# A change to a kernel

A Trainium2 kernel in raw Bass. Each change is traced through the code before it is run; then its result is given, and at the end why.

## The inputs

From the reference program:

~~~python
D_MODEL = 1024
BATCH = 1
SEQ = 1024
DEPTH = 1
CHUNK = 64
EPS = 1e-6
SSM_HEADS = 16
SSM_HEAD_DIM = 64
SSM_D_INNER = SSM_HEADS * SSM_HEAD_DIM
SSM_GROUPS = 2
SSM_STATE = 128
SSM_CONV = 4
SSM_XBC = SSM_D_INNER + 2 * SSM_GROUPS * SSM_STATE
GDN_HEADS = 8
GDN_DK = 128
GDN_DV = 128
GDN_KEY = GDN_HEADS * GDN_DK
GDN_VAL = GDN_HEADS * GDN_DV
GDN_CONV = 4
GDN_QKV = 2 * GDN_KEY + GDN_VAL
D_FF = 4 * D_MODEL
FFN_CONV = 3
PLE_DIM = 256
IN_SIZES = (SSM_D_INNER, SSM_XBC, SSM_HEADS, GDN_QKV, GDN_VAL, GDN_HEADS, GDN_HEADS, 2 * D_MODEL)
IN_SPLITS = tuple(sum(IN_SIZES[:j + 1]) for j in range(len(IN_SIZES) - 1))
D_IN = sum(IN_SIZES)
kernel_name = 'hybrid_ssd_deltanet_parallel_gated_block'
~~~

The reference program's inputs, by name, type and shape:

~~~text
x: float32 [1, 1024, 1024]
p: float32 [1, 1, 1024, 256]
g_mix_pre: float32 [1, 1024]
w_in: float32 [1, 1024, 8736]
conv_ssm_w: float32 [1, 4, 1536]
conv_ssm_b: float32 [1, 1536]
ssm_dt_bias: float32 [1, 16]
ssm_a_log: float32 [1, 16]
ssm_d: float32 [1, 16]
ssm_norm_g: float32 [1, 1024]
conv_gdn_w: float32 [1, 4, 3072]
gdn_dt_bias: float32 [1, 8]
gdn_a_log: float32 [1, 8]
gdn_norm_g: float32 [1, 128]
w_br_ssm: float32 [1, 1024, 1024]
w_br_gdn: float32 [1, 1024, 1024]
w_out: float32 [1, 1024, 1024]
g_mix_post: float32 [1, 1024]
g_ffn_pre: float32 [1, 1024]
w_ffn_gate: float32 [1, 1024, 4096]
w_ffn_up: float32 [1, 1024, 4096]
conv_ffn_w: float32 [1, 3, 4096]
conv_ffn_b: float32 [1, 4096]
w_ffn_down: float32 [1, 4096, 1024]
g_ffn_post: float32 [1, 1024]
w_ple_gate: float32 [1, 1024, 1024]
w_ple_proj: float32 [1, 256, 1024]
g_ple_post: float32 [1, 1024]
~~~

## The kernel

This version passes the check below. Parts that the changes do not touch are left out, as marked.

~~~python
import numpy as np
import concourse.bass as bass
from concourse import mybir
from concourse.alu_op_type import AluOpType as ALU
from contextlib import ExitStack
D_MODEL, SEQ = 1024, 1024
P = 128
KD = D_MODEL // P
NCH = SEQ // P
SSM_HEADS, SSM_HEAD_DIM, SSM_GROUPS = 16, 64, 2
HPG = SSM_HEADS // SSM_GROUPS
GDN_HEADS, GDN_DK = 8, 128
# ... lines 13 to 29 left out
def hybrid_block_kernel(nc, x, p, g_mix_pre, w_in, conv_ssm_w, conv_ssm_b, ssm_dt_bias, ssm_a_log, ssm_d, ssm_norm_g,
# ... lines 31 to 51 left out
    def sem(name):
        return ctx.enter_context(nc.semaphore(name))
    ident = sb("ident", [P, P])
    ones = sb("ones", [P, P])
# ... lines 56 to 75 left out
    ps = ctx.enter_context(nc.psum_tensor("ps", [P, 8, 512], f32))
    def buf(b):
        return ps[:, 2 * b:2 * b + 2, :].rearrange("p a n -> p (a n)")
# ... lines 79 to 145 left out
    sqs = sb("sqs", [P, KD, P], f32, ph2)
# ... lines 147 to 152 left out
    bs = sb("bs", [P, 2 * SSM_GROUPS, P], f32, ph2)
# ... lines 154 to 167 left out
    yrs = sqs[:, 0:SSM_GROUPS, :]
# ... lines 169 to 192 left out
    spill_c = spill.rearrange("j q t -> q j t")
    def weights_k(w):
        return w.rearrange("l (k q) n -> q (l k) n", q=P)
    consts_done = sem("consts_done")
    params_in = sem("params_in")
    hv_in = sem("hv_in")
    hv_done = sem("hv_done")
    x_in = [sem(f"x_in{i}") for i in range(4)]
    grow_in, d_in = sem("grow_in"), sem("d_in")
    x_sq, x_mean, x_fac, h_row = sem("x_sq"), sem("x_mean"), sem("x_fac"), sem("h_row")
    p_in = sem("p_in")
    xt_kept = sem("xt_kept")
    small_in = sem("small_in")
    raw_in = [sem(f"raw_in{i}") for i in range(2)]
    unit_begun = sem("unit_begun")
    pool_met, dve_met = sem("pool_met"), sem("dve_met")
    split_done = sem("split_done")
    tile_done = [sem(f"tile_done{i}") for i in range(NBUF)]
    tile_free = [sem(f"tile_free{i}") for i in range(NBUF)]
    pads_done = sem("pads_done")
    norm_rs = sem("norm_rs")
    norm_h = sem("norm_h")
    hi_done = sem("hi_done")
    lo_done = sem("lo_done")
    head_act = sem("head_act")
    head_dve = sem("head_dve")
    tm_dve = sem("tm_dve")
    tm_act = sem("tm_act")
    cum_kept = sem("cum_kept")
    conv_step = sem("conv_step")
    conv_out = sem("conv_out")
    spilled = [sem(f"spilled{i}") for i in range(2)]
    a_in = sem("a_in")
    a_dn, a_dq = ([sem(f"{n}{i}") for i in range(2)] for n in ("a_dn", "a_dq"))
    a_sq, a_sum, a_rs, a_qk, a_vt, a_bv, a_gram, a_seg, a_exp, a_gd, a_kt, a_kd = (
        sem(n) for n in ("a_sq", "a_sum", "a_rs", "a_qk", "a_vt", "a_bv", "a_gram", "a_seg", "a_exp", "a_gd", "a_kt", "a_kd"))
    kept_qk, kept_bk = sem("kept_qk"), sem("kept_bk")
    kept_d, kept_n = ([sem(f"{n}{i}") for i in range(2)] for n in ("kept_d", "kept_n"))
    blocks_in, sub_step, d_kept, tm_kept = sem("blocks_in"), sem("sub_step"), sem("d_kept"), sem("tm_kept")
    in_xbc, in_qk, in_bv, in_kd, in_mq, in_dec, in_z, in_g, in_nt, in_d = (
        sem(n) for n in ("in_xbc", "in_qk", "in_bv", "in_kd", "in_mq", "in_dec", "in_z", "in_g", "in_nt", "in_d"))
    ys_kept, yg_kept = sem("ys_kept"), sem("yg_kept")
    zeroed, seg_done, xd_ready, xcd_ready, s_ssm_dec, s_gdn_dec = (
        sem(n) for n in ("zeroed", "seg_done", "xd_ready", "xcd_ready", "s_ssm_dec", "s_gdn_dec"))
    r_done, h_done, xt_done, sc_done, ks_done, qs_done, off_done, vn_done, ds_done, o_done, diag_done, st_done, yt_done, \
        yssq_done, ot_done = (
            sem(n) for n in ("r_done", "h_done", "xt_done", "sc_done", "ks_done", "qs_done", "off_done", "vn_done", "ds_done",
# ... lines 240 to 245 stand in the diff
    y_c = y_cm.rearrange("j q t -> q j t")
    nb_c = nb_dram.rearrange("(c h b) (j i) -> c h b j i", h=GDN_HEADS, b=4, j=32)
    d_c = d_dram.rearrange("(c h b) (i j) -> c h b i j", h=2 * GDN_HEADS, b=4, i=32)
    d_rows = d_dram.rearrange("(m c k r) e -> m c k r e", m=2, c=4, k=2)
    N_CONST, N_PARAM_DMA = 15, 12
    def branch_weights(which, n):
        return weights_k((w_br_ssm, w_br_gdn)[which])[:, :, n * 256:(n + 1) * 256]
    y_in, mg_in, res_in, res4_in, out_kept = (
        [sem(f"{n}{i}") for i in range(2)] for n in ("y_in", "mg_in", "res_in", "res4_in", "out_kept"))
    p4_in, x1_kept = sem("p4_in"), sem("x1_kept")
    gated, mixed, acc_done, x1_step, x2_step, e_done, fin_step = (
        sem(n) for n in ("gated", "mixed", "acc_done", "x1_step", "x2_step", "e_done", "fin_step"))
    late_sum, late_ln = sem("late_sum"), sem("late_ln")
    sq_done, gelu_done, f_hi_done, p_hi_done, fconv, f_lo_done, p_lo_done = (
        sem(n) for n in ("sq_done", "gelu_done", "f_hi_done", "p_hi_done", "fconv", "f_lo_done", "p_lo_done"))
    block = ctx.enter_context(nc.Block())
    U_SMALL, U_PROJ = 0, 1
    O_XT = [0, 1, 2, 3, 18, 19, 22, 23]
    O_H = [4, 5, 6, 7, 10, 11, 14, 15]
    O_SMALL, O_XBC0 = 8, 9
    O_P, O_PAR = [26, 27], 30
    O_XBC = 33
    H_SLOTS = [(0, 0), (0, 1), (1, 0), (1, 1)]
    UNUSED = {0: 6, 1: 6, 3: 1}
    O_QKV = O_XBC + XBC_T
    O_TM = O_QKV + 16
    O_QKV1 = O_TM + 2
    O_CUM = O_QKV1 + 4
    O_QKV2 = O_CUM + 3
    O_A = O_QKV2 + 4
    MG_PLAIN = 3
    MG_MIX = MG_T - MG_PLAIN
    O_MG = O_A + 32
    O_MIX = O_MG + MG_PLAIN
    O_BRS = O_MIX + NBUF * MG_MIX
    U_BRS = 1 + N_SPILL
    U_A, U_MG, U_MIX = 1 + J_Z, 1 + J_MG, 1 + J_MG + MG_PLAIN
    def xbc_use(o0, n):
        return O_XBC0 if (o0, n) == (O_XBC, 0) else o0 + n
    PROJ = [("ssm", COL_XBC, 4, J_XS, O_XBC), ("ssm", COL_XBC + 4 * P, XBC_T - 4, J_XS + 4, O_XBC + 4),
            ("gdn", COL_QKV, 16, J_Q, O_QKV), ("gdn", COL_QKV + 16 * P, 4, J_V, O_QKV1),
            ("gdn", COL_QKV + 20 * P, 4, J_V + 4, O_QKV2)]
    A_BUF = O_A % NBUF
    assert A_BUF == 2
    def a_use(m):
        return A_BUF + m % 2, O_A // NBUF + m // 2
    def used_ahead(o, b):
# ... lines 293 to 310 left out
    def wait_buffer(eng, o0, n=0, it=None, per=0):
        b, c = uses(o0, n, it, per)
        if it is not None or c > 0:
            eng.wait_ge(tile_free[b], c)
        return b
# ... lines 316 to 329 left out
    def split_unit(pool, u0, n, it=None, per=0, k=KD):
# ... lines 331 to 349 left out
        nc.gpsimd.tensor_scalar(hi, raw, 1.0, 0.0, ALU.mult, ALU.add).then_inc(split_done, 1)
        pool.wait_ge(split_done, 2 * u + 1 if it is None else it * (2 * per) + (2 * u + 1))
        nc.gpsimd.tensor_tensor(lo, raw, hi.bitcast(f32), ALU.subtract).then_inc(split_done, 1)
    def pe_steps(pe, u, b, ks, mov, lo_from=None, begin=True):
        slot = u % 2
        for k in ks:
# ... lines 356 to 358 left out
            for half in range(2):
                o = ps[:, 2 * b + half, :]
                c = slice(half * 512, half * 512 + 512)
                first = nc.tensor.matmul(o, wh, mov[0][:, k, c], start=(k == 0), stop=False)
                if k == 0 and half == 0:
                    first.then_inc(unit_begun, 1)
                nc.tensor.matmul(o, wh, mov[1][:, k, c], start=False, stop=False)
                last = nc.tensor.matmul(o, wl, mov[0][:, k, c], start=False, stop=(k == KD - 1))
        if ks[-1] == KD - 1:
            last.then_inc(tile_done[b], 1)
    def pe_unit(pe, u0, o0, n, it=None, per=0, mov=None, ready=None, per_o=None):
# ... lines 370 to 372 left out
        pe_steps(pe, u, b, range(KD), mov, ready[1] if ready else None)
        return b
    def token_mean_by_dve(dve, stats, c, squares, n):
        ss, ms, inv, rs = stats
        dve.wait_ge(x_sq, squares)
        nc.vector.tensor_scalar(ms[:, c], ss[:, c], 1.0 / D_MODEL, EPS, ALU.mult, ALU.add).then_inc(x_mean, 1)
        dve.wait_ge(x_mean, n + 1)
        nc.vector.reciprocal(inv[:, c], ms[:, c]).then_inc(x_mean, 1)
    def token_refine_by_dve(dve, stats, c, factors, n):
# ... lines 382 to 387 left out
        nc.vector.tensor_scalar(inv[:, c], inv[:, c], -0.5, 1.5, ALU.mult, ALU.add).then_inc(x_mean, 1)
# ... lines 389 to 395 left out
    def head_softplus(dve):
# ... lines 397 to 403 left out
        then(v.tensor_scalar(r[2], r[1], 2.0, None, ALU.add))
# ... lines 405 to 408 left out
        for odd in (13, 11, 9, 7, 5, 3):
            then(v.scalar_tensor_tensor(out=r[1], in0=r[1], scalar=1.0 / odd, in1=r[3], op0=ALU.add, op1=ALU.mult))
        then(v.scalar_tensor_tensor(out=r[1], in0=r[1], scalar=1.0, in1=r[2], op0=ALU.add, op1=ALU.mult))
        then(v.tensor_scalar(r[0], r[0], 0.0, None, ALU.max))
        then(v.scalar_tensor_tensor(out=r[1], in0=r[1], scalar=2.0, in1=r[0], op0=ALU.mult, op1=ALU.add))
        assert step[0] == HEAD_SP
        dve.wait_ge(hv_done, 2)
        then(v.tensor_scalar(r[2], r[1], hv[:, 3:4], None, ALU.mult))
        assert step[0] == HEAD_L
    def by_chunk(ap):
        return ap.rearrange("p (c r) -> p c r", c=NCH)
    def tm_sources(dve):
        v = nc.vector
        dve.wait_ge(xt_kept, 48)
        b = wait_tile(dve, O_TM, 0)
        v.tensor_copy(tmh[:, :, TM_DT, :], by_chunk(buf(b))).then_inc(tile_free[b], 1)
        b = wait_tile(dve, O_TM, 1)
        v.tensor_copy(hrow[:, 0, :], buf(b)).then_inc(tile_free[b], 1)
        v.memset(hrow[:, 3, :], 0.0).then_inc(tm_dve, 1)
        dve.wait_ge(tile_free[b], uses(O_TM, 1)[1] + 1)
        dve.wait_ge(tm_dve, 1)
        v.tensor_copy(by_chunk(hrow[:, 3, :])[:, :, ROW_U:ROW_U + GDN_HEADS],
                      by_chunk(hrow[:, 0, :])[:, :, ROW_B:ROW_B + GDN_HEADS]).then_inc(tm_dve, 1)
    def tm_sums(dve):
        v = nc.vector
        b = wait_tile(dve, O_CUM, 0)
        v.tensor_copy(tmh[:, :, TM_CUM, :], by_chunk(buf(b))).then_inc(tile_free[b], 1)
        b = wait_tile(dve, O_CUM, 1)
        v.tensor_copy(hrow[:, 1, :], buf(b)).then_inc(tile_free[b], 1)
        b = wait_tile(dve, O_CUM, 2)
        v.tensor_copy(hrow[:, 2, :], buf(b)).then_inc(tile_free[b], 1)
        for i in (0, 2):
            b, c = uses(O_CUM, i)
            dve.wait_ge(tile_free[b], c + 1)
        v.tensor_tensor(tmh[:, :, TM_WD, :], by_chunk(hrow[:, 2, :]), tmh[:, :, TM_CUM, :], ALU.subtract).then_inc(tm_dve, 1)
    HA = GDN_HEADS // 2
    def bank(i, n=1):
        return ps[:, i:i + n, :].rearrange("p a n -> p (a n)")
    def heads_of(batch):
        return slice(batch * HA, batch * HA + HA)
    def wide(ap, n):
        return ap.unsqueeze(2).broadcast_to([P, ap.shape[1], n])
    GIVEN = {
        "sp": (a_in, a_dn[0], a_dn[1], a_dq[0], a_dq[1], in_xbc, in_qk, in_bv, in_kd, in_mq, in_dec, in_z, in_g, in_nt, in_d),
        "pool": (a_seg, seg_done, xd_ready, xcd_ready, s_ssm_dec, s_gdn_dec),
        "pe": (a_sum, a_gram, a_vt, a_kt, r_done, h_done, xt_done, sc_done, ks_done, qs_done, off_done, vn_done, ds_done, o_done,
               diag_done, st_done, yt_done, yssq_done, ot_done),
        "act": (a_sq, a_rs, a_exp, kept_qk, kept_bk, kept_d[0], kept_d[1], kept_n[0], kept_n[1],
                r_copied, bs_copied, dec_exp, vn_copied, osq_done, ysq_done, orst_done, yrs_done, ys_kept, yg_kept),
        "dve": (a_qk, a_bv, a_gd, a_kd, x_scaled, m_ready, x_step, r_step, qs_scaled, y_sum, s_gdn_new, o_sum, s_ssm_new, o_ssq,
                y_mid, o_normed, y_out, yg_out),
    }
    def give(eng, name):
        for s in GIVEN[name]:
            eng.sem_inc(s, 1)
    def after(eng, s, count):
        eng.wait_ge(s, count + 1)
    def tokens(c):
        return slice(c * P, c * P + P)
    def head_cols(c, at, n):
        return tmc[:, c, at:at + n]
    def flat(ap):
        return ap.rearrange("p h t -> p (h t)")
    def ready_to_mix(eng):
        a_ended(eng)
        for s in (kept_qk, kept_bk):
            after(eng, s, 16 * NCH)
        for i in range(2):
            after(eng, kept_d[i], 16 * NCH // 2)
            after(eng, kept_n[i], 64 * NCH // 2)
    def inverse_kept(eng):
        eng.wait_ge(d_kept, 2 * 16 * 8)
    def sp_mixer(sp):
        def block_load(m):
            if m < MG_T // 2:
                load_block(sp, w_in_k[:, :, COL_MG + 2 * P * m:COL_MG + 2 * P * m + 2 * P], (U_MG + 1) // 2, m)
            else:
                load_block(sp, branch_weights(0, m - MG_T // 2), (U_MG + 1) // 2, m)
        def load_qk(c):
            after(sp, ks_done, c * 2)
            after(sp, qs_done, c * 2)
            sp.dma_start(flat(qk[:, :, :]), gdn_in[c, 0]).then_inc(in_qk, 16)
        def load_bv(c):
            after(sp, r_step, c * 4)
            sp.dma_start(flat(bv[:, :, :]), gdn_in[c, 2, :, 0:1024]).then_inc(in_bv, 16)
        def load_xbc(c):
            after(sp, off_done, c)
            after(sp, xd_ready, c)
            after(sp, sc_done, c)
            sp.dma_start(xbc[:, :, :], spill_c[:, 0:XBC_T, tokens(c)]).then_inc(in_xbc, 16)
        def load_kd(c):
            after(sp, ds_done, c * 2)
            sp.dma_start(flat(kdec[:, :, :]), gdn_in[c, 2, :, 1024:2048]).then_inc(in_kd, 16)
        def load_mq(c):
            after(sp, o_done, c * 2)
            sp.dma_start(flat(mq[:, :, :]), gdn_in[c, 1, :, 0:1024]).then_inc(in_mq, 16)
        def load_dec(c):
            after(sp, diag_done, c * 2)
            sp.dma_start(dec[:, :, :], cum_rows[ROW_DT:ROW_DT + SSM_HEADS, tokens(c)].unsqueeze(0).broadcast_to([P, SSM_HEADS, P])
                         ).then_inc(in_dec, 16)
        def load_z(c):
            after(sp, y_mid, c * 2)
# ... lines 511 to 559 left out
    def pool_mixer(pool):
# ... lines 561 to 563 left out
        def decays(c):
# ... lines 565 to 568 left out
            g.tensor_tensor(dec[:, :, :], dec[:, :, :], m_incl[:, :].unsqueeze(1).broadcast_to([P, SSM_HEADS, P]), ALU.add
# ... lines 570 to 616 left out
    def pe_mixer(pe):
        t = nc.tensor
        PA, PB, PC = 2, 4, 6
        mov = (act_hi, act_lo)
        at = [0]
        def gemm(steps):
            for _ in range(steps):
# ... lines 624 to 627 left out
                pe_steps(pe, U_MIX + w, 0, range(k, k + 1), mov)
                at[0] += 1
        def by_head(pair, batch, lhs, rhs_of, done):
            for h in range(HA):
                hh = batch * HA + h
                last = t.matmul(bank(pair + batch)[:, h * P:(h + 1) * P], lhs(hh), rhs_of(hh), start=True, stop=True)
# ... lines 634 to 645 left out
        def x_rows_of(c):
            after(pe, in_xbc, c * 16 + 16)
            for k in range(KD):
                last = t.transpose(bank(PC, 2)[:, k * P:(k + 1) * P], xbc[:, k, :], ident[:, :])
            last.then_inc(xt_done, 1)
        def scores(c):
            for g in range(SSM_GROUPS):
                t.transpose(bank(PA)[:, g * P:(g + 1) * P], xbc[:, KD + g, :], ident[:, :])
            for g in range(SSM_GROUPS):
                last = t.matmul(bank(PA)[:, (2 + g) * P:(3 + g) * P], xbc[:, KD + g, :], xbc[:, KD + 2 + g, :], start=True, stop=True)
            last.then_inc(sc_done, 1)
        def diag(c, g):
            for i in range(HPG):
                h = g * HPG + i
                last = t.matmul(bank(PB, 2)[:, i * P:(i + 1) * P], dec[:, h, :],
# ... lines 661 to 664 left out
        def main(c, more):
# ... lines 666 to 670 left out
                by_head(PA, batch, lambda h: qk[:, 8 + h, :], lambda h: s_gdn[:, h, :], ks_done)
            after(pe, x_step, c * 6 + 6)
            for batch in range(2):
                by_head(PB, batch, lambda h: qk[:, h, :], lambda h: s_gdn[:, h, :], qs_done)
            after(pe, s_ssm_new, c)
            after(pe, yg_out, c)
            after(pe, x_scaled, c + 1)
            for g in range(SSM_GROUPS):
                last = t.matmul(bank(PC + g), xbc[:, KD + 2 + g, :], of_group(s_ssm, g), start=True, stop=True)
            last.then_inc(off_done, 1)
            gemm(steps[0])
            for batch in range(2):
                after(pe, r_step, c * 4 + (2 * batch + 2))
                by_head(PA, batch, lambda h: xinv[:, h, :], lambda h: rhs[:, h, :], vn_done)
            after(pe, m_ready, c * 2 + 2)
            after(pe, qs_scaled, c * 2 + 2)
            diag(c, 0)
            gemm(steps[1])
            after(pe, y_sum, c * 3 + 2)
            diag(c, 1)
            after(pe, in_kd, c * 16 + 16)
            for batch in range(2):
                after(pe, vn_copied, c * 2 + (batch + 1))
                by_head(PC, batch, lambda h: kdec[:, h, :], lambda h: rhs[:, h, :], ds_done)
            after(pe, in_mq, c * 16 + 16)
            for batch in range(2):
                by_head(PA, batch, lambda h: mq[:, h, :], lambda h: rhs[:, h, :], o_done)
            gemm(steps[2])
            after(pe, xcd_ready, c + 1)
            after(pe, s_gdn_new, c * 2 + 2)
            for g in range(SSM_GROUPS):
                last = t.matmul(bank(PC + g), bs[:, g, :], of_group(xcd, g), start=True, stop=True)
            last.then_inc(st_done, 1)
            after(pe, y_sum, c * 3 + 3)
            if more:
                invert_r(c + 1)
            after(pe, o_sum, c * 2 + 2)
            for k in range(KD):
                last = t.transpose(bank(PA, 2)[:, k * P:(k + 1) * P], ysum[:, k * P:(k + 1) * P], ident[:, :])
            last.then_inc(yt_done, 1)
            gemm(steps[3])
            after(pe, s_ssm_new, c + 1)
            if more:
                x_rows_of(c + 1)
                invert_h(c + 1, 0)
                after(pe, y_mid, c * 2 + 1)
                scores(c + 1)
# ... lines 718 to 727 stand in the diff
            gemm(steps[5])
            if more:
                invert_h(c + 1, 2)
            after(pe, o_normed, c + 1)
            after(pe, yrs_done, c * 2 + 1)
            for h in range(GDN_HEADS):
                last = t.transpose(bank(PC, 2)[:, h * P:(h + 1) * P], qs[:, h, :], ident[:, :])
            last.then_inc(ot_done, 1)
            gemm(steps[6])
        ready_to_mix(pe)
        pe.wait_ge(zeroed, 4)
        for b in range(1, NBUF):
            pe.wait_ge(tile_free[b], used_ahead(O_MIX, b))
        gemm(KD)
        invert_r(0)
        gemm(2)
        x_rows_of(0)
        invert_h(0, 0)
        gemm(2)
        scores(0)
        invert_h(0, 1)
        gemm(2)
        invert_h(0, 2)
        gemm(2)
        for c in range(NCH):
            main(c, c < NCH - 1)
        gemm(KD)
        assert at[0] == KD * MG_MIX
        for b in range(1, NBUF):
            pe.sem_inc(tile_done[b], MG_MIX)
    def act_mixer(act):
        a = nc.scalar.activation
        PA, PB, PC = 2, 4, 6
        def mg_evict(w):
            j = J_MG + MG_PLAIN + w
            count = used_ahead(O_MIX, 0) + w
            act.wait_ge(spilled[0], uses_spilled(J_MG + MG_PLAIN, 0) + 16 * w)
            act.wait_ge(tile_done[0], count + 1)
            a(ring_b[:, 0, :], buf(0), ACT.Sigmoid).then_inc(tile_free[0], 1)
            act.wait_ge(tile_free[0], count + 1)
            act.dma_start(spill[j], ring_b[:, 0, :]).then_inc(spilled[0], 16)
        def copy_r(c):
            for batch in range(2):
                after(act, r_done, c * 2 + batch + 1)
                after(act, h_done, c * 6)
                a(flat(rinv[:, heads_of(batch), :]), bank(PB + batch), ACT.Copy).then_inc(r_copied, 1)
        def copy_bs(c):
# ... lines 775 to 777 left out
            a(flat(bs[:, :, :]), bank(PA), ACT.Copy).then_inc(bs_copied, 1)
# ... lines 779 to 781 left out
        def main(c, more):
            for batch in range(2):
                after(act, vn_done, c * 2 + (batch + 1))
                a(flat(rhs[:, heads_of(batch), :]), bank(PA + batch), ACT.Copy).then_inc(vn_copied, 1)
# ... lines 786 to 788 left out
            after(act, y_out, c)
            a(sqs[:, :, :], qs[:, :, :], ACT.Square).then_inc(osq_done, 1)
            if more:
# ... lines 792 to 794 left out
            after(act, y_mid, c * 2 + 2)
            after(act, o_ssq, c + 1)
            a(sqs[:, :, :], yssm[:, :, :], ACT.Square).then_inc(ysq_done, 1)
            if more:
                copy_bs(c + 1)
            after(act, o_normed, c)
# ... lines 801 to 803 left out
            a(f, bank(PC)[:, 0:2 * P], ACT.Ln, scale=1.0 / 512, bias=eps_t[:, 0:1]).then_inc(yrs_done, 1)
# ... lines 805 to 808 left out
            if more:
                exp_dec(c + 1)
            after(act, y_out, c + 1)
            act.dma_start(y_c[:, 0:KD, tokens(c)], yssm[:, :, :]).then_inc(ys_kept, 16)
            after(act, yg_out, c + 1)
# ... lines 814 to 834 left out
        after(act, yg_out, NCH)
        for b in range(1, NBUF):
            act.sem_inc(tile_free[b], MG_MIX)
    def dve_mixer(dve):
        v = nc.vector
        PA, PB, PC = 2, 4, 6
# ... lines 841 to 843 left out
        def scale_x(c):
# ... lines 845 to 847 left out
            v.tensor_tensor(xc[:, :, :], hd(bank(PC, 2)), wide(head_cols(c, DT_D, SSM_HEADS), SSM_HEAD_DIM),
                            ALU.mult).then_inc(x_scaled, 1)
        def invert_x(c, nth):
            for batch in range(2):
# ... lines 852 to 855 left out
                v.tensor_tensor(xinv[:, h, :], hd(bank(PB + batch), HA), dd[:, 8 + h.start:8 + h.stop, :], ALU.add).then_inc(x_step, 1)
        def mix_scores(c):
            after(dve, dec_exp, c + 1)
            after(dve, bs_copied, c + 1)
            for g in range(SSM_GROUPS):
                s = bs[:, 2 + g, :].unsqueeze(1).broadcast_to([P, HPG, P])
                v.tensor_tensor(dec[:, g * HPG:(g + 1) * HPG, :], dec[:, g * HPG:(g + 1) * HPG, :], s, ALU.mult).then_inc(m_ready, 1)
        def add_diag(c, g):
            after(dve, diag_done, c * 2 + (g + 1))
            own = bank(PB, 2).rearrange("p (q b d) -> p q b d", q=HPG // 2, b=4)[:, :, 0:4:3, :]
            yg = ysum[:, g * 512:g * 512 + 512].rearrange("p (q b d) -> p q b d", q=HPG // 2, b=2)
            v.tensor_tensor(yg, own, yg, ALU.add).then_inc(y_sum, 1)
        def main(c, more):
            after(dve, in_bv, c * 16 + 16)
            after(dve, o_done, c * 2)
            for batch in range(2):
                h = heads_of(batch)
                after(dve, ks_done, c * 2 + (batch + 1))
                v.tensor_tensor(rhs[:, h, :], hd(bank(PA + batch), HA), wide(head_cols(c, EXP_U + h.start, HA), P),
                                ALU.mult).then_inc(r_step, 1)
                after(dve, r_step, c * 4 + (2 * batch + 1))
                v.tensor_tensor(rhs[:, h, :], bv[:, h, :], rhs[:, h, :], ALU.subtract).then_inc(r_step, 1)
            for batch in range(2):
                h = heads_of(batch)
                after(dve, qs_done, c * 2 + (batch + 1))
                after(dve, ot_done, c)
                v.tensor_tensor(qs[:, h, :], hd(bank(PB + batch), HA), wide(head_cols(c, EXP_A + h.start, HA), P),
                                ALU.mult).then_inc(qs_scaled, 1)
            after(dve, off_done, c + 1)
            after(dve, yt_done, c)
            v.tensor_tensor(hd(ysum[:, :]), hd(bank(PC, 2)), wide(head_cols(c, EXP_D, SSM_HEADS), SSM_HEAD_DIM),
                            ALU.mult).then_inc(y_sum, 1)
            after(dve, y_sum, c * 3 + 1)
            add_diag(c, 0)
            add_diag(c, 1)
            for batch in range(2):
                h = heads_of(batch)
                after(dve, ds_done, c * 2 + (batch + 1))
                after(dve, s_gdn_dec, c * 2 + (batch + 1))
                v.tensor_tensor(s_gdn[:, h, :], hd(bank(PC + batch), HA), s_gdn[:, h, :], ALU.add).then_inc(s_gdn_new, 1)
            after(dve, qs_scaled, c * 2 + 2)
            for batch in range(2):
                h = heads_of(batch)
                after(dve, o_done, c * 2 + (batch + 1))
                v.tensor_tensor(qs[:, h, :], hd(bank(PA + batch), HA), qs[:, h, :], ALU.add).then_inc(o_sum, 1)
            after(dve, st_done, c + 1)
            after(dve, s_ssm_dec, c + 1)
            v.tensor_tensor(s_ssm[:, :, :], hd(bank(PC, 2)), s_ssm[:, :, :], ALU.add).then_inc(s_ssm_new, 1)
            after(dve, osq_done, c + 1)
            after(dve, orst_done, c * 2)
            v.reduce_sum(orst[:, :], sqs[:, :, :], mybir.AxisListType.X).then_inc(o_ssq, 1)
            after(dve, yt_done, c + 1)
            after(dve, xd_ready, c + 1)
            v.tensor_tensor(yssm[:, :, :], hd(bank(PA, 2), 8), yssm[:, :, :], ALU.add).then_inc(y_mid, 1)
            after(dve, y_mid, c * 2 + 1)
            after(dve, in_z, c * 16 + 16)
# ... lines 912 to 917 stand in the diff
            v.tensor_tensor(qs[:, :, :], qs[:, :, :], wide(orst[:, :], P), ALU.mult).then_inc(o_normed, 1)
            if more:
                invert_x(c + 1, 2)
            after(dve, yrs_done, c * 2 + 2)
            for_g = yssm[:, :, :].rearrange("p (g k) t -> p g k t", g=SSM_GROUPS)
            rs_g = yrs.unsqueeze(2).broadcast_to([P, SSM_GROUPS, 4, P])
            v.tensor_tensor(for_g, for_g, rs_g, ALU.mult).then_inc(y_out, 1)
            after(dve, ot_done, c + 1)
            after(dve, in_g, c * 16 + 16)
            v.scalar_tensor_tensor(out=gt[:, :, :], in0=bank(PC, 2).rearrange("p (h d) -> p h d", h=8), scalar=pcol("gdn_norm_g"),
                                   in1=gt[:, :, :], op0=ALU.mult, op1=ALU.mult).then_inc(yg_out, 1)
            if more:
                mix_scores(c + 1)
        scale_x(0)
        for nth in range(3):
            invert_x(0, nth)
        mix_scores(0)
        inverse_kept(dve)
        for c in range(NCH):
            main(c, c < NCH - 1)
    A_START = [15, 27, 40, 55, 70, 85, 100, 116]
    A_AT = [(s, s + 3 + (c > 0), s + 8 + (c > 0), s + 11 + (c > 0)) for c, s in enumerate(A_START)]
    def pe_a(pe):
        t = nc.tensor
        mov = (act_hi, act_lo)
        def sums(c):
            for i in range(2):
                pe.wait_ge(tile_free[i], O_A // NBUF + 1)
            for i, at in enumerate((8, 0)):
                after(pe, a_sq, 2 * c + i + 1)
                if i == 0:
                    after(pe, a_gd, 4 * c)
                else:
                    after(pe, a_kd, c)
                for half in range(2):
                    last = t.matmul(bank(2 * i + half), ones[:, :], flat(sqn_a[:, at + 4 * half:at + 4 * half + 4, :]),
                                    start=True, stop=True)
                last.then_inc(a_sum, 1)
        def v_rows(c):
            after(pe, a_in, 16 * c + 16)
            after(pe, a_rs, 4 * c + 1)
            for h in range(GDN_HEADS):
                last = t.transpose(bank(0, 2)[:, h * P:(h + 1) * P], qkv_a[:, 16 + h, :], ident[:, :])
            last.then_inc(a_vt, 1)
        def gram(c):
            after(pe, a_qk, 2 * c + 2)
            for batch in range(2):
# ... lines 965 to 968 left out
                for i in range(HA):
                    h = batch * HA + i
                    last = t.matmul(bank(2 - 2 * batch, 2)[:, i * 2 * P:(i + 1) * 2 * P].rearrange("p (a t) -> p a t", a=2),
                                    qkn_a[:, 8 + h, :], qkn_a[:, h:h + 9:8, :], start=True, stop=True)
                last.then_inc(a_gram, 1)
        def k_rows(c):
            after(pe, a_gd, 4 * c + 2)
            for h in range(GDN_HEADS):
                last = t.transpose(bank(2, 2)[:, h * P:(h + 1) * P], qkn_a[:, 8 + h, :], ident[:, :])
# ... lines 978 to 982 left out
        for step in range(16 * KD + 1):
            for what, c in at_step.get(step, []):
                what(c)
            if step < 16 * KD:
# ... lines 987 to 991 left out
                pe_steps(pe, U_A + m, b, range(k, k + 1), mov)
    def act_a(act):
# ... lines 994 to 1008 left out
        def norms(c):
            for k, at in enumerate((8, 0)):
                after(act, a_sum, 2 * c + k + 1)
                a(flat(sqn_a[:, at:at + 8, :]), bank(2 * k, 2), ACT.Ln, bias=eps_t[:, 0:1]).then_inc(a_rs, 1)
# ... lines 1013 to 1038 left out
    def dve_a(dve):
# ... lines 1040 to 1050 left out
        for c in range(NCH):
# ... lines 1052 to 1054 left out
            v.tensor_tensor(bk_a[:, 0], hd(bank(0, 2)), wide(col(c, BETA_U), P), ALU.mult).then_inc(a_bv, 1)
# ... lines 1056 to 1062 left out
            for batch in range(2):
                of = bank(2 - 2 * batch, 2).rearrange("p (h a t) -> p h a t", h=HA, a=2)
# ... lines 1065 to 1073 left out
            v.tensor_tensor(bk_a[:, 1], hd(bank(2, 2)), wide(col(c, WD_A), P), ALU.mult).then_inc(a_kd, 1)
# ... lines 1075 to 1079 left out
    def pool_a(pool):
# ... lines 1081 to 1083 left out
        for m in range(2 * NCH):
# ... lines 1085 to 1098 left out
            g.tensor_tensor(d, d, mask[:, :].unsqueeze(1).broadcast_to([P, GDN_HEADS, P]), ALU.add).then_inc(a_seg, 1)
# ... lines 1100 to 1156 left out
    def substitute(dve, m, steps):
# ... lines 1158 to 1163 left out
        for step in range(*steps):
# ... lines 1165 to 1170 left out
            else:
# ... lines 1172 to 1177 left out
                else:
                    ins = v.tensor_tensor(below, below, x[:, 0:r, 0:j], ALU.add)
# ... lines 1180 to 1187 left out
    U_BRG, U_WO, U_F0 = U_BRS + 8, U_BRS + 16, U_BRS + 32
    U_F1 = U_F0 + 8
# ... lines 1190 to 1192 left out
    O_BRG, O_WO = O_BRS + 8, O_BRS + 16
    O_WO_PAIR = [[O_WO + i for i in (0, 1, 2, 3)], [O_WO + i for i in (4, 6, 7, 9)]]
    O_N1, O_N2 = O_WO + 5, O_WO + 8
    O_F0 = O_WO + 10
    O_F1 = O_F0 + 4
# ... lines 1198 to 1253 left out
    L_Y, L_MIX, L_FFN, L_X2 = KD, 3 * KD, 4 * KD, 5 * KD
# ... lines 1255 to 1327 left out
    def pool_tail(pool):
        for n in range(1, 32):
            split_unit(pool, U_BRS, n)
        def first_split():
            for n in range(8):
                split_unit(pool, U_F0, n)
# ... lines 1334 to 1345 left out
    def pe_half(pe, u, dst, half, mov, lo_from=None):
        slot = u % 2
        pe.wait_ge(split_done, 2 * u + 2)
        for k in range(KD):
            if lo_from is not None:
                pe.wait_ge(lo_done, lo_from(k))
            wh, wl = (w[:, slot, k * P:(k + 1) * P] for w in (w_hi, w_lo))
            first = nc.tensor.matmul(dst, wh, mov[0][:, k, in_half(half)], start=(k == 0), stop=False)
            if k == 0:
                first.then_inc(unit_begun, 1)
            nc.tensor.matmul(dst, wh, mov[1][:, k, in_half(half)], start=False, stop=False)
            last = nc.tensor.matmul(dst, wl, mov[0][:, k, in_half(half)], start=False, stop=(k == KD - 1))
        return last
    def pe_sum(pe, dst, name, h):
        pe.wait_ge(acc_done, adds_before(name, h))
        acc = acc_of(name, h)
        for i in range(2):
            last = nc.tensor.matmul(dst, ones[:, :], acc[:, in_half(i)], start=(i == 0), stop=(i == 1))
        return last
    def pe_short(pe, u, o, it, pu, po, mov_hi, mov_lo):
        slot = u % 2
        pe.wait_ge(split_done, at_it(it, 2 * pu, 2 * u + 2))
        wh, wl = (w[:, slot, :].rearrange("p (k n) -> p k n", k=2) for w in (w_hi, w_lo))
        for n in range(4):
            b = wait_buffer(pe, o, n, it, po)
            for k in range(2):
                for half in range(2):
                    dst = ps[:, 2 * b + half, :]
                    c = slice(half * 512, half * 512 + 512)
                    first = nc.tensor.matmul(dst, wh[:, k, n * P:(n + 1) * P], mov_hi[:, k, c], start=(k == 0), stop=False)
                    if n == 0 and k == 0 and half == 0:
                        first.then_inc(unit_begun, 1)
                    nc.tensor.matmul(dst, wh[:, k, n * P:(n + 1) * P], mov_lo[:, k, c], start=False, stop=False)
                    last = nc.tensor.matmul(dst, wl[:, k, n * P:(n + 1) * P], mov_hi[:, k, c], start=False, stop=(k == 1))
            last.then_inc(tile_done[b], 1)
    def pe_tail(pe):
        mov = (act_hi3, act_lo3)
        for u0, o0, base, y in ((U_BRS, O_BRS, L_Y, mov), (U_BRG, O_BRG, L_Y + KD, (act_hi, act_lo))):
            with pe.Fori(0, 2) as it:
                for n in range(4):
                    pe_unit(pe, u0, o0, n, it, 4, mov=y, ready=(lo_done, base) if n == 0 else None)
        def lone_sum(o, name, h):
            b = wait_buffer(pe, o)
            pe_sum(pe, ps[:, 2 * b, :], name, h).then_inc(tile_done[b], 1)
        def wo_pair(h, m):
            b = wait_buffer(pe, O_WO_PAIR[h][m])
            for i in range(2):
                last = pe_half(pe, U_WO + 8 * h + 2 * m + i, ps[:, 2 * b + i, :], h, mov,
                               (lambda k: L_MIX + k + 1) if h + m + i == 0 else None)
            last.then_inc(tile_done[b], 1)
        for m in range(4):
            wo_pair(0, m)
        wo_pair(1, 0)
        lone_sum(O_N1, "n1", 0)
        wo_pair(1, 1)
        wo_pair(1, 2)
        lone_sum(O_N2, "n2", 0)
        wo_pair(1, 3)
# ... lines 1404 to 1414 stand in the diff
                    pe.wait_ge(late_ln, 4 - n)
                if n == 2:
                    pe.wait_ge(late_ln, 2)
                last = pe_half(pe, U_F0 + 4 + n, ps[:, 2 * bufs[n] + 1, :], 1, mov,
                               (lambda k: L_FFN + 4 + k // 2 + 1) if n == 0 else None)
                last.then_inc(tile_done[bufs[n]], 1)
        def gu(it, g, u, q, o):
            for n in range(GU_U):
                pe_unit(pe, u, o, n, it, PU, mov=mov, per_o=PO)
        def dn(it, g, u, q, o):
            pe.wait_ge(f_lo_done, at_it(it, 4, 2 * g + 2))
            for n in range(DN_U):
                pe_short(pe, u + n, o + 4 * n, it, PU, PO, f_hi[:, g % 2], f_lo[:, g % 2])
        ffn_steps(pe, first_gu, gu, dn)
        def last_dn_pair(h, m):
            g = FFN_GROUPS - 1
            u = U_LAST + m // 2
            b = wait_buffer(pe, O_LAST_PAIR[h][m])
            pe.wait_ge(split_done, 2 * u + 2)
            wh, wl = (w[:, u % 2, :].rearrange("p (k n) -> p k n", k=2) for w in (w_hi, w_lo))
            fh, fl = f_hi[:, g % 2], f_lo[:, g % 2]
            for i in range(2):
                dst = ps[:, 2 * b + i, :]
                c = slice((2 * m + i) % 4 * P, (2 * m + i) % 4 * P + P)
                for k in range(2):
                    first = nc.tensor.matmul(dst, wh[:, k, c], fh[:, k, in_half(h)], start=(k == 0), stop=False)
                    if h == 0 and m == 0 and i == 0 and k == 0:
                        first.then_inc(unit_begun, 1)
                    mid = nc.tensor.matmul(dst, wh[:, k, c], fl[:, k, in_half(h)], start=False, stop=False)
                    last = nc.tensor.matmul(dst, wl[:, k, c], fh[:, k, in_half(h)], start=False, stop=(k == 1))
            last.then_inc(tile_done[b], 1)
        pe.wait_ge(f_lo_done, D_FF // P)
        for m in range(4):
            last_dn_pair(0, m)
        last_dn_pair(1, 0)
        last_dn_pair(1, 1)
        pe.wait_ge(tile_done[uses(O_LAST_PAIR[1][1], 0)[0]], uses(O_LAST_PAIR[1][1], 0)[1] + 1)
        pe.sem_inc(unit_begun, 1)
        lone_sum(O_N3[0], "n3", 0)
        last_dn_pair(1, 2)
        last_dn_pair(1, 3)
        pe.wait_ge(p_lo_done, 2)
        for j in range(8):
            u = U_PP + j // 4
            b = wait_buffer(pe, O_PP_TILE[j])
            pe.wait_ge(split_done, 2 * u + 2)
            wh, wl = (w[:, u % 2, :].rearrange("p (k n) -> p k n", k=2) for w in (w_hi, w_lo))
            c = slice(j % 4 * P, j % 4 * P + P)
            for k in range(2):
                for half in range(2):
                    dst = ps[:, 2 * b + half, :]
# ... lines 1466 to 1473 left out
        def pg_pair(h, m):
            b = wait_buffer(pe, O_PG_PAIR[h][m])
            for i in range(2):
                last = pe_half(pe, U_PG + 8 * h + 2 * m + i, ps[:, 2 * b + i, :], h, mov,
# ... lines 1478 to 1502 left out
    def act_tail(act):
# ... lines 1504 to 1513 left out
        def factor(name, h, o):
            b = wait_tile(act, o)
            rs = rs_of(name, h)
            a(rs, ps[:, 2 * b, :], ACT.Ln, scale=1.0 / D_MODEL, bias=eps_t[:, 0:1]).then_inc(tile_free[b], 1)
            act.wait_ge(tile_free[b], uses(o, 0)[1] + 1)
            a(rs, rs, ACT.Exp, scale=-0.5).then_inc(norm_rs, 1)
        def late_factor(name, nth):
            b, _ = uses(O_F0, 3 - nth)
            rs = rs_of(name, 1)
            act.wait_ge(late_sum, nth + 1)
            a(rs, ps[:, 2 * b + 1, :], ACT.Ln, scale=1.0 / D_MODEL, bias=eps_t[:, 0:1]).then_inc(late_ln, 1)
# ... lines 1525 to 1544 left out
        def wo_out(h, m):
# ... lines 1546 to 1550 left out
            for i in range(2):
                out = a(tile3[:, 2 * m + i, in_half(h)], ps[:, 2 * b + i, :], ACT.Copy, scale=pcol("g_mix_post", 2 * m + i))
# ... lines 1553 to 1576 left out
        act.wait_ge(lo_done, L_FFN + KD)
# ... lines 1578 to 1588 left out
        ffn_steps(act, lambda: gu(None, 0, U_F0, Q_F0, O_F0), gu, lambda *_: None)
# ... lines 1590 to 1652 left out
        a(e_rs[:, :], ones[:, 0:4], ACT.Sqrt).then_inc(x_fac, 1)
# ... lines 1654 to 1666 left out
    def dve_tail(dve):
        v = nc.vector
        def square_sum(name, h, m):
# ... lines 1670 to 1674 left out
            v.tensor_tensor(acc, acc, squares_of(name)[:, i % 2, :], ALU.add).then_inc(acc_done, 1)
        def scale_add(t, gname, rs, h, step, add):
            dve.wait_ge(norm_rs, RS_COUNT[rs, h])
            for k in range(KD):
                v.scalar_tensor_tensor(out=t[:, k, in_half(h)], in0=t[:, k, in_half(h)], scalar=pcol(gname, k),
                                       in1=rs_of(rs, h), op0=ALU.mult, op1=ALU.mult).then_inc(step, 1)
                if k in (3, 5, 7):
                    dve.wait_ge(step, 12 * h + STEP[f"S{k - 2}"])
                    add(h, (k - 3) // 2, 12 * h)
            dve.wait_ge(step, 12 * h + STEP["S7"])
            add(h, 3, 12 * h)
# ... lines 1686 to 1706 left out
        for j in range(8):
# ... lines 1708 to 1711 left out
            v.tensor_tensor(tile3[:, j, :], tile3[:, j, :], ring3[:, j % 2, :], ALU.add).then_inc(mixed, 1)
# ... lines 1713 to 1717 left out
        def out_norm(h):
            def add(m):
                dve.wait_ge(x1_step, 8 * h + X1_STEP[f"A{m}"] - (2 if m < 3 else 1))
                v.tensor_tensor(pair_of(tile3, h, m), pair_of(tile3, h, m), pair_of(res3, h, m), ALU.add).then_inc(x1_step, 1)
# ... lines 1722 to 1726 left out
            for m in range(4):
                v.tensor_tensor(pair_of(tile3, h, m), pair_of(tile3, h, m), rs, ALU.mult).then_inc(x1_step, 1)
                if m:
                    add(m - 1)
            add(3)
        def h_low(h, m):
            dve.wait_ge(hi_done, L_FFN + 4 * h + m + 1)
            v.tensor_tensor(pair_of(act_lo3, h, m), by_two(ring3[:, m % 2, :]), pair_of(act_hi3, h, m).bitcast(f32),
                            ALU.subtract).then_inc(lo_done, 1)
        def ffn_norm(h):
            dve.wait_ge(norm_rs, RS_COUNT["n2", h])
            for m in range(4):
                if m >= 2:
                    dve.wait_ge(lo_done, L_FFN + 4 * h + m - 1)
# ... lines 1741 to 1759 left out
        dve.wait_ge(lo_done, L_FFN + 4)
        ffn_norm(1)
        dve.wait_ge(lo_done, L_FFN + KD)
        v.memset(xin3[:, 0:2], 0.0).then_inc(pads_done, 1)
        dve.wait_ge(pads_done, 3)
        def gu(it, g, u, q, o):
            for i in range(2):
# ... lines 1767 to 1774 left out
                v.tensor_scalar(fa[:, i, :], xin3[:, 2:2 + SEQ], col_of("conv_ffn_w", 2 * 32 + t), col_of("conv_ffn_b", t),
                                ALU.mult, ALU.add).then_inc(fconv, 1)
                for tap in (1, 0):
                    dve.wait_ge(fconv, at_it(it, 12, 3 * t + 2 - tap))
                    v.scalar_tensor_tensor(out=fa[:, i, :], in0=xin3[:, tap:tap + SEQ], scalar=col_of("conv_ffn_w", tap * 32 + t),
                                           in1=fa[:, i, :], op0=ALU.mult, op1=ALU.add).then_inc(fconv, 1)
# ... lines 1781 to 1791 left out
        def dn(it, g, u, q, o):
            for j in range(8):
# ... lines 1794 to 1797 left out
                else:
                    v.tensor_tensor(tile3[:, j, :], buf(b), tile3[:, j, :], ALU.add).then_inc(tile_free[b], 1)
        ffn_steps(dve, lambda: gu(None, 0, U_F0, Q_F0, O_F0), gu, dn)
# ... lines 1801 to 1803 left out
        def dn_add(h, m):
            b = wait_tile(dve, O_LAST_PAIR[h][m])
            v.tensor_tensor(pair_of(tile3, h, m), by_two(buf(b)), pair_of(tile3, h, m), ALU.add).then_inc(tile_free[b], 1)
# ... lines 1807 to 1812 left out
        def x2_add(h, m, base):
            i = 4 * h + m
            dve.wait_ge(res4_in[i % 2], 16 * (i // 2 + 1))
            v.tensor_tensor(pair_of(tile3, h, m), pair_of(tile3, h, m), by_two(res4[:, i % 2, :]), ALU.add).then_inc(x2_step, 1)
# ... lines 1817 to 1828 left out
        def fin_add(h, m, base):
            v.tensor_tensor(pair_of(pj, h, m), pair_of(pj, h, m), pair_of(tile3, h, m), ALU.add).then_inc(fin_step, 1)
# ... lines 1831 to 1849 left out
        for t in range(4):
            b = wait_tile(dve, O_X2T[t])
            v.scalar_tensor_tensor(out=e_rows(t), in0=e_rows(t), scalar=e_rs[:, t:t + 1], in1=by_two(buf(b)),
                                   op0=ALU.mult, op1=ALU.add).then_inc(fin_step, 1)
# ... lines 1854 to 1900 left out
    def _(pool):
        g = nc.gpsimd
        give(pool, "pool")
        inits = [g.memset(w_raw[:, 0, :], 0.0), g.memset(stage[:, :, :], 0.0), g.memset(hv[:, 0:1], 1.0),
                 g.memset(hv[:, 1:4], 0.0), g.memset(ones[:, :], 1.0), g.memset(ident[:, :], 0.0),
# ... lines 1906 to 1924 left out
    def _(pe):
# ... lines 1926 to 1948 left out
        def first_half(u, o, half, between):
# ... lines 1950 to 1952 left out
            for k in range(KD):
# ... lines 1954 to 1956 left out
                o_half, c = ps[:, 2 * b + half, :], slice(half * 512, half * 512 + 512)
# ... lines 1958 to 1985 left out
        mov = (act_hi, act_lo)
        def unit(it, n, j0, o0):
            if j0 or n:
                pe_unit(pe, 1 + j0, o0, n, it, 4, mov=mov)
# ... lines 1990 to 1994 left out
        for kind, col, tiles, j0, o0 in PROJ:
# ... lines 1996 to 2003 left out
            if j0 == J_V:
# ... lines 2005 to 2007 left out
                for half in range(2):
                    c = slice(half * 512, half * 512 + 512)
                    nc.tensor.matmul(ps[:, 2 * b + half, :], tri[:, :], lg[:, c], start=True, stop=False)
                    last = nc.tensor.matmul(ps[:, 2 * b + half, :], ident[:, :], lb[:, c], start=False, stop=True)
# ... lines 2012 to 2019 left out
                for half in range(2):
                    c = slice(half * 512, half * 512 + 512)
                    last = nc.tensor.matmul(ps[:, 2 * b + half, :], ones[:, :], lg[:, c], start=True, stop=True)
                last.then_inc(tile_done[b], 1)
        pe_a(pe)
        pe_unit(pe, U_MG, O_MG, 0, mov=mov)
# ... lines 2026 to 2028 left out
        for m in range(1, MG_PLAIN):
            pe_unit(pe, U_MG, O_MG, m, mov=mov)
# ... lines 2031 to 2117 left out
    def _(dve):
# ... lines 2119 to 2164 left out
        for kind, col, tiles, j0, o0 in PROJ:
            wname, nt, t0 = ("conv_ssm_w", XBC_T, j0) if kind == "ssm" else ("conv_gdn_w", QKV_T, j0 - J_Q)
            def conv(it, n):
# ... lines 2168 to 2179 left out
                v.tensor_scalar(ring_a[:, slot, :], xin[:, slot, 3:3 + SEQ], col_of(wname, 3 * nt + t0 + n),
                                col_of("conv_ssm_b", t0 + n) if kind == "ssm" else None,
                                ALU.mult, *([ALU.add] if kind == "ssm" else [])).then_inc(conv_step, 1)
                for tap in (2, 1, 0):
                    step = 4 * j + 3 - tap
                    dve.wait_ge(conv_step, step if it is None else it * 16 + step)
                    v.scalar_tensor_tensor(out=ring_a[:, slot, :], in0=xin[:, slot, tap:tap + SEQ],
                                           scalar=col_of(wname, tap * nt + t0 + n), in1=ring_a[:, slot, :],
                                           op0=ALU.mult, op1=ALU.add).then_inc(conv_step, 1)
# ... lines 2189 to 2218 left out
~~~

## The check

Each version is built for the chip and then run in the instruction-level simulator with its race detector on. The run must end, and the outputs must be finite and agree with the reference within bounds. A version can fail by a data race, a semaphore race, a deadlock, NaN or inf, wrong values, a read of memory that it has not written, or a refusal by the build. The simulator fills memory that was never written with NaN and refuses most reads of bytes that still belong to an earlier tile. The race detector takes semaphore waits and drains, with what follows from them, as order. Queue order serves between TensorE's matmuls and transposes, except in the row-tile case below; on another engine it does not order a compute instruction's write after an earlier compute instruction's read, whatever the distance. It also counts as data races, when nothing orders them, two engines on one PSUM bank and 32-partition quadrant, reads included; two matmuls from different row tiles of one tiling mode into one bank and quadrant; and two Pool instructions in which different Q7 cores both read or both write the same 16 partitions, the cores being counted from each operand's start partition. A wait on an engine's compute instruction covers its earlier compute instructions. Most reads of SBUF or PSUM bytes last written under another tensor's name are refused, padding included.

## Change 1, to the kernel above

~~~diff
--- before.py
+++ after.py
@@ -240,6 +240,7 @@
                              "o_done", "diag_done", "st_done", "yt_done", "yssq_done", "ot_done"))
     r_copied, bs_copied, dec_exp, vn_copied, osq_done, ysq_done, orst_done, yrs_done = (
         sem(n) for n in ("r_copied", "bs_copied", "dec_exp", "vn_copied", "osq_done", "ysq_done", "orst_done", "yrs_done"))
+    y_pairs = sem("y_pairs")
     x_scaled, m_ready, x_step, r_step, qs_scaled, y_sum, s_gdn_new, o_sum, s_ssm_new, o_ssq, y_mid, o_normed, y_out, yg_out = (
         sem(n) for n in ("x_scaled", "m_ready", "x_step", "r_step", "qs_scaled", "y_sum", "s_gdn_new", "o_sum", "s_ssm_new",
                          "o_ssq", "y_mid", "o_normed", "y_out", "yg_out"))
@@ -718,10 +719,10 @@
             gemm(steps[4])
             if more:
                 after(pe, x_scaled, c + 2)
-            after(pe, ysq_done, c + 1)
+            after(pe, y_pairs, c + 1)
             for g in range(SSM_GROUPS):
-                for k in range(4):
-                    last = t.matmul(bank(PC)[:, g * P:(g + 1) * P], ones[:, :], sqs[:, 4 * g + k, :], start=(k == 0), stop=(k == 3))
+                for k in range(2):
+                    last = t.matmul(bank(PC)[:, g * P:(g + 1) * P], ones[:, :], sqs[:, 4 * g + k, :], start=(k == 0), stop=(k == 1))
             last.then_inc(yssq_done, 1)
             if more:
                 invert_h(c + 1, 1)
@@ -912,6 +913,10 @@
             v.tensor_tensor(yssm[:, :, :], yssm[:, :, :], zt[:, :, :], ALU.mult).then_inc(y_mid, 1)
             if more:
                 scale_x(c + 1)
+            after(dve, ysq_done, c + 1)
+            by_group = sqs[:, :, :].rearrange("p (g k) t -> p g k t", g=SSM_GROUPS)
+            v.tensor_tensor(by_group[:, :, 0:2, :], by_group[:, :, 0:2, :], by_group[:, :, 2:4, :], ALU.add).then_inc(y_pairs, 1)
+            if more:
                 invert_x(c + 1, 0)
                 invert_x(c + 1, 1)
             after(dve, orst_done, c * 2 + 2)
@@ -1404,11 +1409,11 @@
         def first_gu():
             bufs = [uses(O_F0, n)[0] for n in range(4)]
             for n in range(4):
+                wait_buffer(pe, O_F0, n)
+                pe_half(pe, U_F0 + n, ps[:, 2 * bufs[n], :], 0, mov, (lambda k: L_FFN + k // 2 + 1) if n == 0 else None)
                 if n == 0:
                     wait_buffer(pe, O_F0, 3)
                     pe_sum(pe, ps[:, 2 * bufs[3] + 1, :], "n1", 1).then_inc(late_sum, 1)
-                wait_buffer(pe, O_F0, n)
-                pe_half(pe, U_F0 + n, ps[:, 2 * bufs[n], :], 0, mov, (lambda k: L_FFN + k // 2 + 1) if n == 0 else None)
             pe_sum(pe, ps[:, 2 * bufs[2] + 1, :], "n2", 1).then_inc(late_sum, 1)
             for n in range(4):
                 if n >= 2:
~~~

### Trace

1. The hunks, in order.
   - Hunk 1 creates the semaphore `y_pairs`.
   - Hunk 2, PE `main`: the wait before the y sum of squares moves from `ysq_done` to `y_pairs`. The matmuls into bank 6, columns 0 to 255, use two `sqs` slices per group instead of four.
   - Hunk 3, DVE `main`: an in-place pair add on `sqs` with increment `y_pairs`, behind a wait on `ysq_done`, placed before `invert_x(c + 1, 0)`.
   - Hunk 4, PE `first_gu`: the "n1" sum into bank `2 * bufs[3] + 1` moves behind `pe_half` of n = 0.

2. Values of hunk 3. `sqs` is [128, 8, 128]. The view "(g k)" with g=2 gives k=4, so slice 4g+k. The add makes slices 0,1 = 0,1 + 2,3 and slices 4,5 = 4,5 + 6,7. PE reads `sqs[:, 4 * g + k, :]` with k in 0..1, which is 0,1 and 4,5, with `start=(k == 0), stop=(k == 1)`. The ones matmul then sums all four squares per group. The arithmetic is right. Both DVE inputs are SBUF from partition 0, one quadrant, and the output coincides exactly with the first input.

3. Does the add race with ACT or DVE on `sqs`? ACT writes it by `a(sqs[:, :, :], yssm[:, :, :], ACT.Square).then_inc(ysq_done, 1)`, and DVE waits `after(dve, ysq_done, c + 1)`. The earlier DVE read, `reduce_sum`, increments `o_ssq`, and ACT waits `after(act, o_ssq, c + 1)` before that Square. DVE's wait therefore also orders the add behind the reduction. The access closes.

4. What value does the PE wait need? `after` is `eng.wait_ge(s, count + 1)`. The extra one is supplied by `give`, which runs `for s in GIVEN[name]: eng.sem_inc(s, 1)`. For `ysq_done` this works: it stands in the "act" tuple, starts at 1, and reaches 2 after the first Square, which meets `wait_ge(ysq_done, 2)` at c = 0.

5. The same count for `y_pairs`. PE executes `after(pe, y_pairs, c + 1)`, that is `wait_ge(y_pairs, c + 2)`: 2 at c = 0, 5 at c = 3, 9 at c = 7. The increment is one `.then_inc(y_pairs, 1)` per chunk. Is there a given one? The "dve" tuple is printed whole: `a_qk, a_bv, a_gd, a_kd, x_scaled, m_ready, x_step, r_step, qs_scaled, y_sum, s_gdn_new, o_sum, s_ssm_new, o_ssq, y_mid, o_normed, y_out, yg_out`. It holds no `y_pairs`, and neither do the other four tuples, also printed whole. The diff leaves `GIVEN` alone. The name is new in hunk 1, so left-out lines of the passing code cannot raise it. After chunk 0's add the value is 1, while PE needs 2.

6. Can DVE reach chunk 1's add and supply the second increment? After the add in chunk 0, DVE must pass `after(dve, yrs_done, c * 2 + 2)`, a raw value of 3. ACT's Ln for `yrs` reads `bank(PC)[:, 0:2 * P]`. Its wait is in lines left out, so a second path is used: DVE also waits `after(dve, ot_done, c + 1)`, raw 2 at c = 0. `ot_done` starts at 1 and is raised in PE `main` only after the `y_pairs` wait. PE is one instruction stream and stands at that wait, so `ot_done` stays 1. DVE cannot enter `main(1, ...)`, and the second increment never comes. This is a closed cycle: PE waits for DVE's chunk 1 add, and DVE waits for PE's chunk 0 transposes. It holds on every schedule.

7. Does the earlier DVE wait on `ysq_done` make its own cycle? ACT's Square needs `y_mid` raw 3 and `o_ssq` raw 2, both raised by DVE before the new wait. PE reaches `x_rows_of(c + 1)`, which serves `scale_x(c + 1)`, before its own stop. No printed wait there needs `invert_x(c + 1, 0)`. ACT lines 792 to 794 are left out. Nothing further is found here.

8. Hunk 4. The "n1" sum still waits `acc_done` inside `pe_sum`, and it goes to the odd bank of buffer `bufs[3]` behind `wait_buffer(pe, O_F0, 3)`. For n = 0, `pe_half` now first waits `lo_done` up to L_FFN + 4. Whether DVE raises those before it needs the late "n1" factor lies in lines left out (1741 to 1759). `late_sum` still counts n1 first and n2 second. In any case this is after the mixer, which is never passed.

9. Weighing. The pair sum and its memory ordering hold. The count on `y_pairs` is one short because `after` adds one that nothing gives. PE stops in chunk 0 of the mixer, with DVE behind it. No race or wrong value was found ahead of that point. The forecast is a deadlock, met on every schedule.

Verdict before the run: it deadlocks (chance of passing: 2 in 100).

### Result

The version deadlocked.

~~~text
DeadlockException: Deadlock detected!
simulate(): machine quiescent with 30 timeline(s) still parked — deadlock:
  core 0 I-10179: parked on SemWait { wait: SyncWait { sync_type: semaphore, id: 203, ant_name: Some("yssq_done"), wait_mode: sem_ge_imm, wait_value: Some(2), wait_reg: None }, receive_overhead_ns: 8 }
  core 0 I-12055: parked on SemWait { wait: SyncWait { sync_type: semaphore, id: 191, ant_name: Some("h_done"), wait_mode: sem_ge_imm, wait_value: Some(10), wait_reg: None }, receive_overhead_ns: 7 }
  core 0 I-1357: parked on SemWait { wait: SyncWait { sync_type: semaphore, id: 195, ant_name: Some("qs_done"), wait_mode: sem_ge_imm, wait_value: Some(4), wait_reg: None }, receive_overhead_ns: 35 }
[cut]
~~~

## Trying a fix

Step 5 found it: `y_pairs` is in no `GIVEN` tuple, so PE never counts 2. The parked `yssq_done` wait for 2 is the sum behind that stop; the rest is cut. The "dve" tuple must give the extra one, leaving `after` and the pair sum unchanged.

~~~diff
--- before.py
+++ after.py
@@ -458,5 +458,5 @@
                 r_copied, bs_copied, dec_exp, vn_copied, osq_done, ysq_done, orst_done, yrs_done, ys_kept, yg_kept),
         "dve": (a_qk, a_bv, a_gd, a_kd, x_scaled, m_ready, x_step, r_step, qs_scaled, y_sum, s_gdn_new, o_sum, s_ssm_new, o_ssq,
-                y_mid, o_normed, y_out, yg_out),
+                y_mid, y_pairs, o_normed, y_out, yg_out),
     }
     def give(eng, name):
~~~

DVE now gives `y_pairs` one and each pair add brings the next, so PE's wait for `c + 2` is met once chunk c's add has finished, never earlier. The memory order around `sqs` stays closed. The risk is hunk 4, hidden until now: if DVE or ACT produces half 0 of the normalised input only after the late "n1" factor, PE stops in `first_gu`. Those lines are left out, so a second deadlock remains possible, though less likely than a pass. Chance of passing: 62 in 100.

The patched version passed the check.

The run confirms the given count, and that neither the pair sum nor hunk 4's moved "n1" sum stops or races in the simulator; the patched version was not run on a chip. No run tested hunk 4 alone. The patch cures the fault, adds no order beyond what the change intended and gives up no part of it. By the same count, PE's wait could be mended instead, as `pe.wait_ge(y_pairs, c + 1)`; that form was not run. The message did not cut everything after `yssq_done`: it also prints parked waits on `h_done` for 10 and on `qs_done` for 4.

## Why change 1 failed

The code's own rule decides the case: a semaphore waited on through `after` needs one increment more than the work supplies, and only `give`, from the names in `GIVEN`, supplies it. Before the change PE waited here on `ysq_done`, which stands in the "act" tuple. On a chip (not run) the same wait could not be met: the Trainium skill's page "Debugging Trainium Hangs" lists unsatisfiable semaphore waits as a cause of hangs.

The trace in hindsight. The forecast of a deadlock was right, and step 5 decided it. Step 6 is right that chunk 1's add is out of reach, but the cycle closes earlier than its waits on `yrs_done` and `ot_done`. By the message DVE likely parks on `h_done` at 10, in `invert_x(c + 1, 1)`, for want of PE's `invert_h(c + 1, 1)`; the wait's own lines are left out. Steps 7 and 8 left points open on left-out lines. The patched version still has the moved "n1" sum, the two-slice matmuls and the in-place add, so those doubts close for the simulator.

To carry over. When a new semaphore is waited on through a helper that adds one to the count, check that the same semaphore is in the list that gives the initial one, or wait for the plain count without the helper, and work out the first trip's value.
